# A change to a kernel

A Trainium2 kernel in Tile. Each change is traced through the code before it is run; then its result is given, and at the end why.

## The inputs

From the reference program:

~~~python
D_MODEL = 1024
BATCH = 1
SEQ = 256
DEPTH = 2
D_MIX = D_MODEL
CONV_CH = D_MIX // 2
SGU_CH = D_MIX - CONV_CH
CONV_GROUPS = 8
SGU_HEADS = 4
SGU_HEAD_DIM = SGU_CH // SGU_HEADS
CONV_WIDTH = 31
CHUNK = 128
D_IN = 2 * CONV_CH + 2 * SGU_CH
D_FF = 2816
N_EXPERTS = 8
TOP_K = 2
N_DENSE = (DEPTH + 1) // 2
N_MOE = DEPTH // 2
EPS = 1e-6
kernel_name = "hybrid_conv_gmlp_moe_block"
_drawn_inputs = setup_inputs
def setup_inputs(seed: int = 0) -> dict:
    key = jax.random.key(seed)
    ks = jax.random.split(key, 24)
    nrm = lambda k, shp, s: jax.random.normal(k, shp, jnp.float32) * s
    L = DEPTH
    return {
        "x": nrm(ks[0], (BATCH, SEQ, D_MODEL), 1.0),
        "norm_mix": 1.0 + nrm(ks[1], (L, D_MODEL), 0.05),
        "w_in": nrm(ks[2], (L, D_MODEL, D_IN), D_MODEL ** -0.5),
        "conv_w": nrm(ks[3], (L, CONV_WIDTH, 1, CONV_CH), CONV_WIDTH ** -0.5),
        "conv_b": nrm(ks[4], (L, CONV_CH), 0.02),
        "conv_ng": 1.0 + nrm(ks[5], (L, CONV_CH), 0.05),
        "conv_nb": nrm(ks[6], (L, CONV_CH), 0.02),
        "sgu_ng": 1.0 + nrm(ks[7], (L, SGU_CH), 0.05),
        "sgu_nb": nrm(ks[8], (L, SGU_CH), 0.02),
        "sgu_w": nrm(ks[9], (L, SGU_HEADS, CHUNK, CHUNK), CHUNK ** -0.5),
        "sgu_b": 1.0 + nrm(ks[10], (L, SGU_HEADS, CHUNK), 0.1),
        "w_out": nrm(ks[11], (L, D_MIX, D_MODEL), D_MIX ** -0.5),
        "norm_ffn": 1.0 + nrm(ks[12], (L, D_MODEL), 0.05),
        "ffn_wg": nrm(ks[13], (N_DENSE, D_MODEL, D_FF), D_MODEL ** -0.5),
        "ffn_wu": nrm(ks[14], (N_DENSE, D_MODEL, D_FF), D_MODEL ** -0.5),
        "ffn_wd": nrm(ks[15], (N_DENSE, D_FF, D_MODEL), D_FF ** -0.5),
        "moe_router": nrm(ks[16], (N_MOE, D_MODEL, N_EXPERTS), D_MODEL ** -0.5),
        "moe_wg": nrm(ks[17], (N_MOE, N_EXPERTS, D_MODEL, D_FF), D_MODEL ** -0.5),
        "moe_wu": nrm(ks[18], (N_MOE, N_EXPERTS, D_MODEL, D_FF), D_MODEL ** -0.5),
        "moe_wd": nrm(ks[19], (N_MOE, N_EXPERTS, D_FF, D_MODEL), D_FF ** -0.5),
        "norm_final": 1.0 + nrm(ks[20], (D_MODEL,), 0.05),
    }
def setup_inputs(seed=0):
    import zlib
    import numpy as np
    out = dict(_drawn_inputs(seed))
    spreads = {}
    factors = {'conv_nb': 3.632, 'sgu_nb': 3.929}
    for name, (base, spread) in spreads.items():
        noise = np.random.default_rng([zlib.crc32(name.encode()), seed]).standard_normal(out[name].shape)
        drawn = base * np.exp(spread * noise) if base else spread * noise
        out[name] = __import__('jax').numpy.asarray(drawn.astype(out[name].dtype))
    for name, factor in factors.items():
        out[name] = (out[name] * factor).astype(out[name].dtype)
    return out
~~~

## The kernel

This version passes the check below. Parts that the changes do not touch are left out, as marked.

~~~python
from contextlib import ExitStack
import concourse.bass as bass
import concourse.tile as tile
from concourse import mybir
from concourse._compat import with_exitstack
F32 = mybir.dt.float32
F32R = mybir.dt.float32r
I32 = mybir.dt.int32
AF = mybir.ActivationFunctionType
OP = mybir.AluOpType
AX = mybir.AxisListType
PSUM = bass.MemoryType.PSUM
P = 128
S = 256
NT = 2
D = 1024
KD = D // P
# ... lines 18 to 22 left out
KF = FF // P
E = 8
EPS = 1e-6
CHUNKS = [(0, 512), (512, 512), (1024, 512), (1536, 512), (2048, 512), (2560, 256)]
# ... lines 27 to 39 left out
):
    nc = tc.nc
    V = nc.vector
    A = nc.scalar
    G = nc.gpsimd
    T = nc.tensor
    consts = ctx.enter_context(tc.tile_pool(name="consts", bufs=1))
    rawp = ctx.enter_context(tc.tile_pool(name="raw", bufs=RAW_BUFS))
    splitp = ctx.enter_context(tc.tile_pool(name="split", bufs=SPLIT_BUFS))
    mmp = ctx.enter_context(tc.tile_pool(name="mm", bufs=6, space=PSUM))
    trp = ctx.enter_context(tc.tile_pool(name="tr", bufs=2, space=PSUM))
    xs = consts.tile([P, NT, D], F32, name="xs")
    xv = x[0].rearrange("(t p) d -> p t d", p=P)
    for t in range(NT):
        nc.sync.dma_start(xs[:, t], xv[:, t])
    def mm_tile(name):
        return mmp.tile([P, 512], F32, name=name, tag="mm")
    def tr_tile(name="ptr"):
        return trp.tile([P, 512], F32, name=name, tag="tr")
    units = []
    def col_units(w, c0, n, native=()):
        wv = w.rearrange("(k p) f -> p k f", p=P)
        per = 2048 // n
        ids = []
        for k0 in range(0, KD, per):
            for h in ((2,) if k0 // per in native else (0, 1)):
                ids.append(len(units))
                units.append((wv[:, k0:k0 + per, c0:c0 + n], h, n))
        return ids
    def row_units(w, k0, k1, native=False):
        wv = w.rearrange("(k p) f -> p k f", p=P)
        ids = []
        for k in range(k0, k1, 2):
            for h in ((2,) if native else (0, 1)):
                ids.append(len(units))
                units.append((wv[:, k:k + 2, :], h, D))
        return ids
    plan = {}
    for l in range(2):
        for hf in range(2):
            plan[l, "gate", hf] = col_units(w_in[l], 512 + hf * 256, 256, NATIVE[f"gate{hf}"])
            plan[l, "a", hf] = col_units(w_in[l], hf * 256, 256, NATIVE[f"a{hf}"])
        for nm, c0 in (("v", 1536), ("u", 1024)):
            plan[l, nm] = col_units(w_in[l], c0, 512, NATIVE[nm])
        plan[l, "og"] = row_units(w_out[l], 4, 8, True)
        plan[l, "oc"] = row_units(w_out[l], 0, 4, True)
        if l == 0:
            for ci, (c0, n) in enumerate(CHUNKS):
                plan["fg", ci] = col_units(ffn_wg[0], c0, n)
                plan["fu", ci] = col_units(ffn_wu[0], c0, n)
            plan["fd"] = row_units(ffn_wd[0], 0, KF)
    for e in range(E):
        for ci, (c0, n) in enumerate(CHUNKS):
            plan["mg", e, ci] = col_units(moe_wg[0, e], c0, n)
            plan["mu", e, ci] = col_units(moe_wu[0, e], c0, n)
        plan["md", e] = row_units(moe_wd[0, e], 0, KF)
    st = dict(next=0, raw=None)
    ready = {}
    def unit_next():
        i = st["next"]
        st["next"] += 1
        ap, h, n = units[i]
        if h != 1:
            st["raw"] = rawp.tile([P, 2048], F32, name="wraw")
            nc.sync.dma_start(st["raw"].rearrange("p (k f) -> p k f", f=n), ap)
        if h == 2:
            ready[i] = (st["raw"], None)
            return
        src = st["raw"][:, h * 1024:(h + 1) * 1024]
        hi = splitp.tile([P, 1024], F32R, name="whi")
        lo = splitp.tile([P, 1024], F32R, name="wlo")
        A.activation(hi, src, AF.Copy)
        V.tensor_sub(lo, src, hi.bitcast(F32))
        ready[i] = (hi, lo)
    def unit(i):
        while st["next"] <= min(i + AHEAD, len(units) - 1):
            unit_next()
        return ready.pop(i)
    bg = []
    def pump(n):
        for _ in range(min(n, len(bg))):
            bg.pop(0)()
    def passes(bank, n, w, lo, xs_, c, t, first, last):
        sl = slice(t * P, (t + 1) * P)
        if lo is None:
            T.matmul(bank, xs_[2][:, c, sl], w, start=first, stop=last)
        else:
            T.matmul(bank, xs_[0][:, c, sl], w, start=first, stop=False)
            T.matmul(bank, xs_[0][:, c, sl], lo, start=False, stop=False)
            T.matmul(bank, xs_[1][:, c, sl], w, start=False, stop=last)
    def proj(ids, n, xs_, banks, pumps=0):
        k = 0
        for i in ids:
            hi, lo = unit(i)
            for q in range((2048 if lo is None else 1024) // n):
                for t, b in enumerate(banks):
                    ws = slice(q * n, (q + 1) * n)
                    passes(b[:, :n], n, hi[:, ws], None if lo is None else lo[:, ws], xs_, k, t, k == 0, k == KD - 1)
                k += 1
            pump(pumps)
    def down(ids, k0, as_, banks, first, last, pumps=0):
        k = k0
        for j, i in enumerate(ids):
            hi, lo = unit(i)
            nq = 2 if lo is None else 1
# ... lines 145 to 160 stand in the diff
    G.memset(ident, 0.0)
    G.affine_select(out=ident, in_=ident, compare_op=OP.not_equal, fill=1.0, base=0,
                    pattern=[[-1, P]], channel_multiplier=1)
    trim = consts.tile([P, P], F32, name="trim")
    G.memset(trim, 1.0)
    G.affine_select(out=trim, in_=trim, compare_op=OP.is_ge, fill=0.0, base=0,
                    pattern=[[1, P]], channel_multiplier=-1)
    ones = consts.tile([P, P], F32, name="ones")
    G.memset(ones, 1.0)
    blk = consts.tile([P, P], F32, name="blk")
    G.memset(blk, 0.0)
    G.memset(blk[0:64, 0:64], 1.0 / 64)
    G.memset(blk[64:128, 64:128], 1.0 / 64)
    cen = consts.tile([P, P], F32, name="cen")
    V.tensor_sub(cen, ident, blk)
    setup = tc.alloc_tile_pool(name="setup", bufs=1)
    rows = setup.tile([64, P], F32, name="rows")
    nc.scalar.dma_start(rows[0:16], norm_mix.rearrange("l (k p) -> (l k) p", p=P))
    nc.scalar.dma_start(rows[16:32], norm_ffn.rearrange("l (k p) -> (l k) p", p=P))
    nc.scalar.dma_start(rows[32:40], conv_b.rearrange("l (k p) -> (l k) p", p=P))
    nc.scalar.dma_start(rows[40:48], conv_ng.rearrange("l (k p) -> (l k) p", p=P))
    nc.scalar.dma_start(rows[48:56], conv_nb.rearrange("l (k p) -> (l k) p", p=P))
    nc.scalar.dma_start(rows[56:64], sgu_b.rearrange("l h t -> (l h) t"))
    crow = setup.tile([W * NC4, 2, P], F32, name="crow")
    nc.scalar.dma_start(crow, conv_w.rearrange("l w o (k p) -> (w o k) l p", p=P))
    vt = consts.tile([P, 64], F32, name="vt")
    cwt = consts.tile([P, 2, W * NC4], F32, name="cwt")
    ps = tr_tile()
    T.transpose(ps[:, :64], rows, ident[:64, :64])
    for l in range(2):
        T.transpose(ps[:, 64 + 128 * l:64 + 128 * l + W * NC4], crow[:, l], ident[:W * NC4, :W * NC4])
    A.activation(vt, ps[:, :64], AF.Copy)
    for l in range(2):
        A.activation(cwt[:, l], ps[:, 64 + 128 * l:64 + 128 * l + W * NC4], AF.Copy)
    setup.release()
    gfin = consts.tile([P, D], F32, name="gfin")
    nc.scalar.dma_start(gfin, bass.AP(tensor=norm_final.tensor, offset=norm_final.offset, ap=[[0, P], [1, D]]))
    smallp = ctx.enter_context(tc.tile_pool(name="small", bufs=2))
    def rsqrt(o, v, n):
        t = smallp.tile([P, 16], I32, name="rs_t")
        y = smallp.tile([P, 16], F32, name="rs_y")
        z = smallp.tile([P, 16], F32, name="rs_z")
        t, y, z = t[:, :n], y[:, :n], z[:, :n]
        V.tensor_scalar(t, v.bitcast(I32), 1, None, op0=OP.logical_shift_right)
        V.tensor_scalar(y.bitcast(I32), t, -1.0, float(0x5F3759DF), op0=OP.mult, op1=OP.add)
        for i in range(3):
            V.tensor_tensor(z, y, y, op=OP.mult)
            V.scalar_tensor_tensor(z, z, -0.5, v, op0=OP.mult, op1=OP.mult)
            V.scalar_tensor_tensor(o if i == 2 else y, z, 1.5, y, op0=OP.add, op1=OP.mult)
    def rms(pool):
        sq = pool.tile([P, D], F32, name="sq_scr", tag="scr")
        ms = smallp.tile([P, NT], F32, name="ms")
        va = smallp.tile([P, NT], F32, name="rms_v")
        r = smallp.tile([P, NT], F32, name="rstd")
        for t in range(NT):
            A.activation(sq, xs[:, t], AF.Square, accum_out=ms[:, t:t + 1])
        V.tensor_scalar(va, ms, 1.0 / D, EPS, op0=OP.mult, op1=OP.add)
        rsqrt(r, va, NT)
        return r
    def transpose_pair(src, k2):
        ps = tr_tile()
        for q in range(2):
            for t in range(NT):
                T.transpose(ps[:, q * S + t * P:q * S + (t + 1) * P], src[:, t, (2 * k2 + q) * P:(2 * k2 + q + 1) * P], ident)
        return ps
    def x_transposed(pool, g0, full):
        xh = pool.tile([P, KD, S], F32R, name="xh")
        xl = pool.tile([P, KD, S], F32R, name="xl")
        xf = pool.tile([P, KD, S], F32, name="xf") if full else None
        for k2 in range(KD // 2):
            ps = transpose_pair(xs, k2)
            for q in range(2):
                k = k2 * 2 + q
                g = vt[:, g0 + k:g0 + k + 1]
                src = ps[:, q * S:(q + 1) * S]
                A.activation(xh[:, k], src, AF.Copy, scale=g)
                V.scalar_tensor_tensor(xl[:, k], src, g, xh[:, k].bitcast(F32), op0=OP.mult, op1=OP.subtract)
                if full:
                    A.activation(xf[:, k], src, AF.Copy, scale=g)
        return xh, xl, xf
    def split_ps(h, l, ps):
        A.activation(h, ps, AF.Copy)
        V.tensor_sub(l, ps, h.bitcast(F32))
    def mixer(l):
        with ExitStack() as c2:
            pool = c2.enter_context(tc.tile_pool(name=f"mix{l}", bufs=1))
            xt = x_transposed(pool, 8 * l, True)
            r = rms(pool)
# ... lines 249 to 252 left out
            for i, g in enumerate((sgu_ng, sgu_nb)):
                nc.scalar.dma_start(sgb[:, i], bass.AP(tensor=g.tensor, offset=g.offset + l * C, ap=[[0, P], [1, C]]))
            cpad = pool.tile([P, NC4, PAD + S], F32, name="cpad")
            G.memset(cpad[:, :, :PAD], 0.0)
# ... lines 257 to 260 left out
            acc = pool.tile([P, NC4, S], F32, name="acc")
            xc = pool.tile([P, NC4, S], F32, name="xc")
            sqc = pool.tile([P, NC4, S], F32, name="sqc", tag="scr")
            y = pool.tile([P, KD, S], F32, name="y")
            def taps(cc, w):
                on_act = w > 0 and w <= ACT_TAPS
                def f():
                    col = w * NC4 + cc
                    if on_act:
                        pr = pool.tile([P, 2, S], F32, name="pr", bufs=2)
                        for q in range(2):
                            A.activation(pr[:, q], cpad[:, cc + q, w:w + S], AF.Copy, scale=cwt[:, l, col + q:col + q + 1])
                        V.tensor_tensor(acc[:, cc:cc + 2], acc[:, cc:cc + 2], pr, op=OP.add)
                        return
                    for q in range(2):
                        c = cc + q
                        wv = cwt[:, l, col + q:col + q + 1]
                        src = cpad[:, c, w:w + S]
                        if w == 0:
                            V.tensor_scalar(acc[:, c], src, wv, vt[:, 32 + 4 * l + c:33 + 4 * l + c], op0=OP.mult, op1=OP.add)
                        else:
                            V.scalar_tensor_tensor(acc[:, c], src, wv, acc[:, c], op0=OP.mult, op1=OP.add)
                return f
            def conv_norm(c0, m):
                def f():
                    n = 4 * m
                    for c in range(c0, c0 + m):
                        ps = tr_tile("pcen")
                        T.matmul(ps[:, :S], cen, acc[:, c], start=True, stop=True)
                        A.activation(sqc[:, c], ps[:, :S], AF.Square)
                        A.activation(xc[:, c], ps[:, :S], AF.Copy)
                    ps = tr_tile("pvar")
                    for q in range(m):
                        for t in range(NT):
                            o = q * 4 + t * 2
                            T.matmul(ps[:, o:o + 2], sqc[:, c0 + q, t * P:(t + 1) * P], blk[:, 0:128:64], start=True, stop=True)
                    va = smallp.tile([P, 8], F32, name="cvar")
                    rs = smallp.tile([P, 8], F32, name="crs")
                    V.tensor_scalar(va[:, :n], ps[:, :n], EPS, None, op0=OP.add)
                    rsqrt(rs[:, :n], va[:, :n], n)
                    rb = smallp.tile([P, 8, 64], F32, name="crb", bufs=1)
                    A.activation(rb[:, :n], rs[:, :n, None].to_broadcast([P, n, 64]), AF.Copy)
                    ps = tr_tile("prb")
                    for q in range(m):
                        for t in range(NT):
                            o = q * 4 + t * 2
                            T.transpose(ps[:, q * S + t * P:q * S + (t + 1) * P], rb[:, o:o + 2], ident)
                    V.tensor_tensor(xc[:, c0:c0 + m], xc[:, c0:c0 + m], ps[:, :m * S].rearrange("p (c s) -> p c s", c=m), op=OP.mult)
                    for c in range(c0, c0 + m):
                        i = 4 * l + c
                        A.activation(y[:, c], xc[:, c], AF.Silu, scale=vt[:, 40 + i:41 + i], bias=vt[:, 48 + i:49 + i])
                return f
            for hf in range(2):
                cs = slice(hf * 256, (hf + 1) * 256)
                bk = [mm_tile("zg") for _ in range(NT)]
                proj(plan[l, "gate", hf], 256, xt, bk, pumps=PUMPS["g1"])
                for t in range(NT):
                    A.activation(sig[:, t, cs], bk[t][:, :256], AF.Sigmoid, scale=r[:, t:t + 1])
                bk = [mm_tile("za") for _ in range(NT)]
                proj(plan[l, "a", hf], 256, xt, bk, pumps=PUMPS["a1"])
                for t in range(NT):
                    V.scalar_tensor_tensor(cg[:, t, cs], bk[t][:, :256], r[:, t:t + 1], sig[:, t, cs], op0=OP.mult, op1=OP.mult)
                ps = transpose_pair(cg, hf)
                A.activation(cpad[:, 2 * hf:2 * hf + 2, PAD:], ps.rearrange("p (c s) -> p c s", c=2), AF.Copy)
                bg.extend(taps(2 * hf, w) for w in range(W))
                bg.append(conv_norm(2 * hf, 2))
            bk = [mm_tile("zv") for _ in range(NT)]
            proj(plan[l, "v"], 512, xt, bk, pumps=PUMPS["v"])
            for t in range(NT):
                A.activation(v[:, t], bk[t], AF.Gelu, scale=r[:, t:t + 1])
            ps = tr_tile()
            for h in range(4):
                T.transpose(ps[:, h * P:(h + 1) * P], swr[:, h], ident)
            V.tensor_tensor(wst, ps.rearrange("p (h t) -> p h t", h=4),
                            trim[:, None, :].to_broadcast([P, 4, P]), op=OP.mult)
            st6 = smallp.tile([P, 8, 6], F32, name="st6")
            mv = smallp.tile([P, 8, 2], F32, name="mv")
            for i in range(8):
                t, h = divmod(i, 4)
                V.bn_stats(st6[:, i], v[:, t, h * P:(h + 1) * P])
                V.bn_aggr(mv[:, i], st6[:, i])
            va = smallp.tile([P, 8], F32, name="vva")
            rv = smallp.tile([P, 8], F32, name="rv")
            nb = smallp.tile([P, 8], F32, name="nb")
            V.tensor_scalar(va, mv[:, :, 1], EPS, None, op0=OP.add)
            rsqrt(rv, va, 8)
            V.scalar_tensor_tensor(nb, mv[:, :, 0], -1.0, rv, op0=OP.mult, op1=OP.mult)
            for i in range(8):
                t, h = divmod(i, 4)
                A.activation(v[:, t, h * P:(h + 1) * P], v[:, t, h * P:(h + 1) * P], AF.Identity,
                             scale=rv[:, i:i + 1], bias=nb[:, i:i + 1])
            for i in range(2):
                V.tensor_tensor(v, v, sgb[:, i, None, :].to_broadcast([P, NT, C]), op=(OP.mult, OP.add)[i])
            bk = [mm_tile("zu") for _ in range(NT)]
            proj(plan[l, "u"], 512, xt, bk, pumps=PUMPS["u"])
            for t in range(NT):
                A.activation(u[:, t], bk[t], AF.Gelu, scale=r[:, t:t + 1])
            for t in range(NT):
                sp = mm_tile("sp")
                for h in range(4):
                    T.matmul(sp[:, h * P:(h + 1) * P], wst[:, h], v[:, t, h * P:(h + 1) * P], start=True, stop=True)
                for h in range(4):
                    sl = slice(h * P, (h + 1) * P)
                    V.scalar_tensor_tensor(u[:, t, sl], sp[:, sl], vt[:, 56 + 4 * l + h:57 + 4 * l + h], u[:, t, sl],
                                           op0=OP.add, op1=OP.mult)
            for c2_ in range(2):
                ps = transpose_pair(u, c2_)
                A.activation(y[:, 4 + c2_ * 2:6 + c2_ * 2], ps.rearrange("p (c s) -> p c s", c=2), AF.Copy)
            bk = [[mm_tile("wo") for _ in range(2)] for _ in range(NT)]
            down(plan[l, "og"], 4, (None, None, y), bk, True, False, pumps=PUMPS["og"])
            pump(len(bg))
            down(plan[l, "oc"], 0, (None, None, y), bk, False, True)
            for h in range(2):
                for t in range(NT):
# ... lines 375 to 381 stand in the diff
        else:
            A.activation(sg[:, :n], pg[:, :n], AF.Silu, scale=g_scale)
            V.scalar_tensor_tensor(sg[:, :n], pu[:, :n], g_scale, sg[:, :n], op0=OP.mult, op1=OP.mult)
        return sg
    def dense():
        with ExitStack() as c2:
            pool = c2.enter_context(tc.tile_pool(name="ffn", bufs=1))
            xt = x_transposed(pool, 16, False)
            r = rms(pool)
            ah = pool.tile([P, KF, S], F32R, name="ah")
            al = pool.tile([P, KF, S], F32R, name="al")
            def transposes(ci, sgs):
                c0, n = CHUNKS[ci]
                for j2 in range(n // 256):
                    ps = tr_tile()
                    for q in range(2):
                        for t in range(NT):
                            o = j2 * 256 + q * P
                            T.transpose(ps[:, q * S + t * P:q * S + (t + 1) * P], sgs[t][:, o:o + P], ident)
                    k = c0 // P + j2 * 2
                    split_ps(ah[:, k:k + 2], al[:, k:k + 2], ps.rearrange("p (c s) -> p c s", c=2))
            pend = None
            for ci, (c0, n) in enumerate(CHUNKS):
                pg = [mm_tile("pg") for _ in range(NT)]
                proj(plan["fg", ci], n, xt, pg)
                if pend is not None:
                    transposes(*pend)
                pu = [mm_tile("pu") for _ in range(NT)]
                proj(plan["fu", ci], n, xt, pu)
                pend = (ci, [act_unit(pool, n, pg[t], pu[t], r[:, t:t + 1], "sg") for t in range(NT)])
            bk = [[mm_tile("pd") for _ in range(2)] for _ in range(NT)]
            ids = plan["fd"]
            down(ids[:4], 0, (ah, al), bk, True, False)
            transposes(*pend)
            down(ids[4:], 4, (ah, al), bk, False, True)
            for h in range(2):
                for t in range(NT):
                    sl = slice(h * 512, (h + 1) * 512)
                    V.tensor_tensor(xs[:, t, sl], xs[:, t, sl], bk[t][h], op=OP.add)
    def moe():
        with ExitStack() as c2:
# ... lines 423 to 429 stand in the diff
            cint = pool.tile([P, 1], I32, name="cint")
            pool = tc.alloc_tile_pool(name="route", bufs=1)
            gffn = pool.tile([P, D], F32, name="gffn")
# ... lines 433 to 439 stand in the diff
                            pattern=[[1, E], [-1, E]], channel_multiplier=0)
            trs = pool.tile([P, P], F32, name="trs")
# ... lines 442 to 495 stand in the diff
            V.tensor_reduce(l12[:, 0], sc, axis=AX.X, op=OP.add)
            V.tensor_tensor(sc, lg, top2, op=OP.mult)
# ... lines 498 to 503 stand in the diff
            V.tensor_scalar(g12[:, 1], dl, -0.5, 0.5, op0=OP.mult, op1=OP.add)
            for t in range(NT):
                V.tensor_scalar(gate[:, t], top1[:, t], g12[:, 0, t:t + 1], None, op0=OP.mult)
                V.scalar_tensor_tensor(gate[:, t], top2[:, t], g12[:, 1, t:t + 1], gate[:, t], op0=OP.mult, op1=OP.add)
            pc = tr_tile("pcnt")
            for t in range(NT):
                T.matmul(pc[:, 0:E], ones, sel[:, t], start=(t == 0), stop=(t == NT - 1))
            cmax = pool.tile([P, 1], F32, name="cmax")
            V.tensor_reduce(cmax, pc[:, :E], axis=AX.X, op=OP.max)
# ... lines 513 to 536 stand in the diff
            al = pool.tile([P, KF, P], F32R, name="mal")
            def transposes(ci, sg):
                c0, n = CHUNKS[ci]
                m = n // P
                ps = tr_tile()
                for q in range(m):
# ... lines 543 to 590 stand in the diff
                ready.clear()
                st.update(next=0)
                ex = []
                for e in range(E):
# ... lines 595 to 626 stand in the diff
def kernel(**inputs):
    import numpy as _np
    import concourse.bacc as _bacc
    from concourse.bass_utils import run_bass_kernel_spmd as _run
    nc = _bacc.Bacc("TRN2", target_bir_lowering=False, num_devices=1)
    arrays, args = {}, []
    for name in _INS:
        a = _np.ascontiguousarray(inputs[name])
        arrays[f"in_{name}_dram"] = a
        args.append(nc.dram_tensor(f"in_{name}_dram", a.shape, mybir.dt.from_np(a.dtype), kind="ExternalInput").ap())
    for i, (shape, dtype) in enumerate(_OUTS):
        args.append(nc.dram_tensor(f"out_{i}_dram", shape, mybir.dt.from_np(_np.dtype(dtype)), kind="ExternalOutput").ap())
    with tile.TileContext(nc) as tc:
        hybrid_trunk(tc, *args)
    r = _run(nc, [arrays], core_ids=[0])
    return r.results[0]["out_0_dram"]
~~~

## The check

Each version is built for the chip and then run in the instruction-level simulator with its race detector on. The run must end, and the outputs must be finite and agree with the reference within bounds. A version can fail by a data race, a semaphore race, a deadlock, NaN or inf, wrong values, a read of memory that it has not written, or a refusal by the build. The simulator fills memory that was never written with NaN and refuses most reads of bytes that still belong to an earlier tile. Tile gives a tile its slot at its first write; tiles of one tag take their slots in the order in which the code first writes them, while other ready work may be reordered; a deadlock over slots is found when the kernel is built.

## Change 1, to the kernel above

~~~diff
--- before.py
+++ after.py
@@ -145,16 +145,17 @@
             for q in range(nq):
                 f = first and j == 0 and q == 0
                 z = last and j == len(ids) - 1 and q == nq - 1
-                for t in range(len(banks)):
-                    sl = slice(t * P, (t + 1) * P)
-                    if lo is None:
-                        seq = ((hi, as_[2][:, k, sl]),)
-                    else:
-                        seq = ((hi, as_[0][:, k, sl]), (lo, as_[0][:, k, sl]), (hi, as_[1][:, k, sl]))
-                    for pi, (w, s) in enumerate(seq):
-                        for h in range(2):
-                            o = q * D + h * 512
-                            T.matmul(banks[t][h], s, w[:, o:o + 512], start=(f and pi == 0), stop=(z and pi == len(seq) - 1))
+                for hs in (((0,), (1,)) if z else ((0, 1),)):
+                    for t in range(len(banks)):
+                        sl = slice(t * P, (t + 1) * P)
+                        if lo is None:
+                            seq = ((hi, as_[2][:, k, sl]),)
+                        else:
+                            seq = ((hi, as_[0][:, k, sl]), (lo, as_[0][:, k, sl]), (hi, as_[1][:, k, sl]))
+                        for pi, (w, s) in enumerate(seq):
+                            for h in hs:
+                                o = q * D + h * 512
+                                T.matmul(banks[t][h], s, w[:, o:o + 512], start=(f and pi == 0), stop=(z and pi == len(seq) - 1))
                 k += 1
             pump(pumps)
     ident = consts.tile([P, P], F32, name="ident")
@@ -375,7 +376,7 @@
                     sl = slice(h * 512, (h + 1) * 512)
                     V.tensor_tensor(xs[:, t, sl], xs[:, t, sl], bk[t][h], op=OP.add)
     def act_unit(pool, n, pg, pu, g_scale, name):
-        sg = pool.tile([P, 512], F32, name=name, bufs=4)
+        sg = pool.tile([P, 512], F32, name=name, tag="msg", bufs=4)
         if g_scale is None:
             A.activation(sg[:, :n], pg[:, :n], AF.Silu)
             V.tensor_tensor(sg[:, :n], sg[:, :n], pu[:, :n], op=OP.mult)
@@ -423,7 +424,7 @@
             pool = c2.enter_context(tc.tile_pool(name="moe", bufs=1))
             hh = pool.tile([P, NT, D], F32R, name="hh")
             hl = pool.tile([P, NT, D], F32R, name="hl")
-            oh = pool.tile([P, E, NT, P], F32R, name="oh")
+            oh = pool.tile([P, NT, E, P], F32R, name="oh")
             pos = pool.tile([P, NT, E], F32, name="pos")
             gate = pool.tile([P, NT, E], F32, name="gate")
             iot = pool.tile([P, P], F32, name="iot")
@@ -433,7 +434,7 @@
             nc.scalar.dma_start(gffn, bass.AP(tensor=norm_ffn.tensor, offset=norm_ffn.offset + D, ap=[[0, P], [1, D]]))
             rw = pool.tile([P, KD, E], F32, name="rw")
             nc.scalar.dma_start(rw, moe_router[0].rearrange("(k p) e -> p k e", p=P))
-            G.iota(iot, pattern=[[1, P]], base=0, channel_multiplier=0, allow_small_or_imprecise_dtypes=True)
+            G.iota(iot, pattern=[[1, P]], base=-1024, channel_multiplier=0, allow_small_or_imprecise_dtypes=True)
             tri8 = pool.tile([P, E, E], F32, name="tri8")
             G.memset(tri8, 1.0)
             G.affine_select(out=tri8, in_=tri8, compare_op=OP.is_gt, fill=0.0, base=0,
@@ -442,54 +443,60 @@
             G.memset(trs, 1.0)
             G.affine_select(out=trs, in_=trs, compare_op=OP.is_gt, fill=0.0, base=0,
                             pattern=[[1, P]], channel_multiplier=-1)
-            r = rms(pool)
-            h = pool.tile([P, NT, D], F32, name="h")
-            for t in range(NT):
-                V.scalar_tensor_tensor(h[:, t], xs[:, t], r[:, t:t + 1], gffn, op0=OP.mult, op1=OP.mult)
-                A.activation(hh[:, t], h[:, t], AF.Copy)
             ht = pool.tile([P, KD, S], F32, name="ht")
             for k2 in range(KD // 2):
-                ps = tr_tile()
+                ps = transpose_pair(xs, k2)
                 for q in range(2):
                     k = k2 * 2 + q
-                    for t in range(NT):
-                        T.transpose(ps[:, q * S + t * P:q * S + (t + 1) * P], h[:, t, k * P:(k + 1) * P], ident)
-                A.activation(ht[:, k2 * 2:k2 * 2 + 2], ps.rearrange("p (c s) -> p c s", c=2), AF.Copy)
+                    g = vt[:, 24 + k:25 + k]
+                    if k2 < 2:
+                        A.activation(ht[:, k], ps[:, q * S:(q + 1) * S], AF.Copy, scale=g)
+                    else:
+                        V.tensor_scalar(ht[:, k], ps[:, q * S:(q + 1) * S], g, None, op0=OP.mult)
             pl = tr_tile("plog")
             for t in range(NT):
                 for k in range(KD):
                     T.matmul(pl[:, t * E:(t + 1) * E], ht[:, k, t * P:(t + 1) * P], rw[:, k], start=(k == 0), stop=(k == KD - 1))
             lg = pool.tile([P, NT, E], F32, name="lg")
             V.tensor_copy(lg, pl[:, :NT * E].rearrange("p (t e) -> p t e", t=NT))
-            for t in range(NT):
-                V.tensor_sub(hl[:, t], h[:, t], hh[:, t].bitcast(F32))
+            xg_ = pool.tile([P, NT, D], F32, name="xg_")
+            r = rms(pool)
             gt = pool.tile([P, NT, E, E], F32, name="gt")
             eq = pool.tile([P, NT, E, E], F32, name="eq")
             rank = pool.tile([P, NT, E], F32, name="rank")
-            for t in range(NT):
-                other = lg[:, t, None, :].to_broadcast([P, E, E])
-                mine = lg[:, t, :, None].to_broadcast([P, E, E])
-                V.tensor_tensor(gt[:, t], other, mine, op=OP.is_gt)
-                V.tensor_tensor(eq[:, t], other, mine, op=OP.is_equal)
-                V.tensor_tensor(eq[:, t], eq[:, t], tri8, op=OP.mult)
+            other = lg[:, :, None, :].to_broadcast([P, NT, E, E])
+            mine = lg[:, :, :, None].to_broadcast([P, NT, E, E])
+            V.tensor_tensor(gt, other, mine, op=OP.is_gt)
+            V.tensor_tensor(eq, other, mine, op=OP.is_equal)
+            V.tensor_tensor(eq, eq, tri8[:, None].to_broadcast([P, NT, E, E]), op=OP.mult)
             V.tensor_tensor(gt, gt, eq, op=OP.add)
             V.tensor_reduce(rank, gt, axis=AX.X, op=OP.add)
             top1 = pool.tile([P, NT, E], F32, name="top1")
             top2 = pool.tile([P, NT, E], F32, name="top2")
             sel = pool.tile([P, NT, E], F32, name="sel")
             V.tensor_scalar(sel, rank, 2.0, None, op0=OP.is_lt)
-            V.tensor_scalar(top1, rank, 1.0, None, op0=OP.is_lt)
-            V.tensor_sub(top2, sel, top1)
             pp = tr_tile("ppos")
             T.matmul(pp[:, 0:E], trs, sel[:, 0], start=True, stop=True)
             T.matmul(pp[:, E:2 * E], ones, sel[:, 0], start=True, stop=False)
             T.matmul(pp[:, E:2 * E], trs, sel[:, 1], start=False, stop=True)
-            V.tensor_scalar(pos, sel, -1024.0, 1024.0, op0=OP.mult, op1=OP.add)
-            V.tensor_tensor(pos, pos, pp[:, :2 * E].rearrange("p (t e) -> p t e", t=NT), op=OP.add)
-            def one_hot(e, dst):
-                for t in range(NT):
-                    V.tensor_scalar(dst[:, t], iot, pos[:, t, e:e + 1], None, op0=OP.is_equal)
-            one_hot(0, oh[:, 0])
+            V.scalar_tensor_tensor(pos, sel, -1024.0, pp[:, :2 * E].rearrange("p (t e) -> p t e", t=NT), op0=OP.mult, op1=OP.add)
+            def one_hot(e0):
+                for t in range(NT):
+                    V.tensor_tensor(oh[:, t, e0:e0 + 2], iot[:, None, :].to_broadcast([P, 2, P]),
+                                    pos[:, t, e0:e0 + 2, None].to_broadcast([P, 2, P]), op=OP.is_equal)
+            one_hot(0)
+            for hf in range(2):
+                cs = slice(hf * 512, (hf + 1) * 512)
+                for t in range(NT):
+                    V.tensor_tensor(xg_[:, t, cs], xs[:, t, cs], gffn[:, cs], op=OP.mult)
+            for hf in range(2):
+                cs = slice(hf * 512, (hf + 1) * 512)
+                for t in range(NT):
+                    A.activation(hh[:, t, cs], xg_[:, t, cs], AF.Copy, scale=r[:, t:t + 1])
+                    V.scalar_tensor_tensor(hl[:, t, cs], xg_[:, t, cs], r[:, t:t + 1], hh[:, t, cs].bitcast(F32),
+                                           op0=OP.mult, op1=OP.subtract)
+            V.tensor_scalar(top1, rank, 1.0, None, op0=OP.is_lt)
+            V.tensor_sub(top2, sel, top1)
             sc = pool.tile([P, NT, E], F32, name="sc")
             l12 = pool.tile([P, 2, NT], F32, name="l12")
             V.tensor_tensor(sc, lg, top1, op=OP.mult)
@@ -498,6 +505,7 @@
             V.tensor_reduce(l12[:, 1], sc, axis=AX.X, op=OP.add)
             dl = pool.tile([P, NT], F32, name="dl")
             V.tensor_sub(dl, l12[:, 0], l12[:, 1])
+            V.tensor_tensor(dl, dl, r, op=OP.mult)
             A.activation(dl, dl, AF.Tanh, scale=0.5)
             g12 = pool.tile([P, 2, NT], F32, name="g12")
             V.tensor_scalar(g12[:, 0], dl, 0.5, 0.5, op0=OP.mult, op1=OP.add)
@@ -513,24 +521,25 @@
             V.tensor_copy(cint, cmax)
             pool.release()
             pool = c2.enter_context(tc.tile_pool(name="experts", bufs=1))
-            def gather(ohe):
-                xh = pool.tile([P, KD, P], F32R, name="xgh", bufs=2)
-                xl = pool.tile([P, KD, P], F32R, name="xgl", bufs=2)
-                for src, dst in ((hh, xh), (hl, xl)):
-                    for k4 in range(2):
+            def gather(e0):
+                xh = pool.tile([P, KD, 2 * P], F32R, name="xgh")
+                xl = pool.tile([P, KD, 2 * P], F32R, name="xgl")
+                for k2 in range(KD // 2):
+                    for src, dst in ((hh, xh), (hl, xl)):
                         ps = tr_tile("pgat")
-                        for q in range(4):
-                            k = k4 * 4 + q
+                        for q in range(2):
+                            k = k2 * 2 + q
                             for t in range(NT):
-                                T.matmul(ps[:, q * P:(q + 1) * P], src[:, t, k * P:(k + 1) * P], ohe[:, t],
+                                T.matmul(ps[:, q * 256:(q + 1) * 256], src[:, t, k * P:(k + 1) * P],
+                                         oh[:, t, e0:e0 + 2].rearrange("p e s -> p (e s)"),
                                          start=(t == 0), stop=(t == NT - 1))
-                        A.activation(dst[:, k4 * 4:k4 * 4 + 4], ps.rearrange("p (k s) -> p k s", k=4), AF.Copy)
+                        A.activation(dst[:, k2 * 2:k2 * 2 + 2], ps.rearrange("p (k s) -> p k s", k=2), AF.Copy)
                 return xh, xl
-            def back(ohe):
-                pt = pool.tile([P, NT, P], F32R, name="pt", bufs=2)
+            def back(e, tag="pt"):
+                pt = pool.tile([P, NT, P], F32R, name=tag, tag=tag, bufs=2 if tag == "pt" else 1)
                 ps = tr_tile("ppt")
                 for t in range(NT):
-                    T.transpose(ps[:, t * P:(t + 1) * P], ohe[:, t].bitcast(F32), ident)
+                    T.transpose(ps[:, t * P:(t + 1) * P], oh[:, t, e].bitcast(F32), ident)
                 A.activation(pt, ps[:, :S].rearrange("p (t s) -> p t s", t=NT), AF.Copy)
                 return pt
             ah = pool.tile([P, KF, P], F32R, name="mah")
@@ -543,48 +552,20 @@
                     T.transpose(ps[:, q * P:(q + 1) * P], sg[:, q * P:(q + 1) * P], ident)
                 k = c0 // P
                 split_ps(ah[:, k:k + m], al[:, k:k + m], ps[:, :n].rearrange("p (c s) -> p c s", c=m))
-            def combine(e, pd, pt):
+            def combine(e, pd, pt, after=None):
                 oh_ = pool.tile([P, 2, 512], F32R, name="eoh")
                 ol_ = pool.tile([P, 2, 512], F32R, name="eol")
                 for h2 in range(2):
                     split_ps(oh_[:, h2], ol_[:, h2], pd[h2])
-                for h2 in range(2):
-                    for t in range(NT):
+                for t in range(NT):
+                    for h2 in range(2):
                         ps = tr_tile("pcomb")
                         T.matmul(ps, pt[:, t], oh_[:, h2], start=True, stop=False)
                         T.matmul(ps, pt[:, t], ol_[:, h2], start=False, stop=True)
                         sl = slice(h2 * 512, (h2 + 1) * 512)
                         V.scalar_tensor_tensor(xs[:, t, sl], ps, gate[:, t, e:e + 1], xs[:, t, sl], op0=OP.mult, op1=OP.add)
-            xg = gather(oh[:, 0])
-            prev = None
-            for e in range(E):
-                xh, xl = xg
-                pend = None
-                for ci, (c0, n) in enumerate(CHUNKS):
-                    pg = mm_tile("mpg")
-                    proj(plan["mg", e, ci], n, (xh, xl), [pg])
-                    if pend is not None:
-                        transposes(*pend)
-                    if ci == 0:
-                        pt = back(oh[:, e])
-                        if prev is not None:
-                            combine(*prev)
-                            prev = None
-                    pu = mm_tile("mpu")
-                    proj(plan["mu", e, ci], n, (xh, xl), [pu])
-                    pend = (ci, act_unit(pool, n, pg, pu, None, "msg"))
-                    if ci == 2 and e + 1 < E:
-                        one_hot(e + 1, oh[:, e + 1])
-                pd = [mm_tile("mpd") for _ in range(2)]
-                ids = plan["md", e]
-                down(ids[:4], 0, (ah, al), [pd], True, False)
-                transposes(*pend)
-                down(ids[4:16], 4, (ah, al), [pd], False, False)
-                if e + 1 < E:
-                    xg = gather(oh[:, e + 1])
-                down(ids[16:], 16, (ah, al), [pd], False, True)
-                prev = (e, pd, pt)
-            combine(*prev)
+                    if after is not None:
+                        after(t)
             def second_half():
                 V.tensor_scalar(pos, pos, -128.0, None, op0=OP.add)
                 units.clear()
@@ -595,32 +576,75 @@
                     g = [(col_units(moe_wg[0, e], c0, n), col_units(moe_wu[0, e], c0, n)) for c0, n in CHUNKS]
                     ex.append((g, row_units(moe_wd[0, e], 0, KF)))
                 for e in range(E):
-                    one_hot(e, oh[:, e])
-                    xh, xl = gather(oh[:, e])
-                    pt = back(oh[:, e])
+                    if e % 2 == 0:
+                        one_hot(e)
+                        xg2 = gather(e)
+                    pt = back(e, "pt2")
                     for ci, (c0, n) in enumerate(CHUNKS):
                         pg = mm_tile("mpg")
-                        proj(ex[e][0][ci][0], n, (xh, xl), [pg])
+                        proj(ex[e][0][ci][0], n, slots(xg2, e), [pg])
                         pu = mm_tile("mpu")
-                        proj(ex[e][0][ci][1], n, (xh, xl), [pu])
+                        proj(ex[e][0][ci][1], n, slots(xg2, e), [pu])
                         transposes(ci, act_unit(pool, n, pg, pu, None, "msg"))
                     pd = [mm_tile("mpd") for _ in range(2)]
                     down(ex[e][1], 0, (ah, al), [pd], True, True)
                     combine(e, pd, pt)
+            def slots(xg, e):
+                o = (e % 2) * P
+                return tuple(v[:, :, o:o + P] for v in xg)
+            xg = gather(0)
+            prev = None
+            for e in range(E):
+                xt = slots(xg, e)
+                pend = None
+                for ci, (c0, n) in enumerate(CHUNKS):
+                    pg = mm_tile("mpg")
+                    proj(plan["mg", e, ci], n, xt, [pg])
+                    if pend is not None:
+                        transposes(*pend)
+                    if ci == 0:
+                        pt = back(e)
+                        if prev is not None:
+                            combine(*prev)
+                            prev = None
+                    pu = mm_tile("mpu")
+                    proj(plan["mu", e, ci], n, xt, [pu])
+                    pend = (ci, act_unit(pool, n, pg, pu, None, "msg"))
+                    if ci == 2 and e % 2 and e + 1 < E:
+                        one_hot(e + 1)
+                pd = [mm_tile("mpd") for _ in range(2)]
+                ids = plan["md", e]
+                down(ids[:4], 0, (ah, al), [pd], True, False)
+                transposes(*pend)
+                down(ids[4:16], 4, (ah, al), [pd], False, False)
+                if e % 2 and e + 1 < E:
+                    xg = gather(e + 1)
+                down(ids[16:], 16, (ah, al), [pd], False, True)
+                prev = (e, pd, pt)
             cnt = nc.values_load(cint[0:1, 0:1], min_val=0, max_val=S)
             with tc.If(cnt > P):
                 second_half()
+            ov = out[0].rearrange("(t p) d -> p t d", p=P)
+            def finish(t):
+                ms = smallp.tile([P, 2], F32, name="fms")
+                va = smallp.tile([P, 2], F32, name="fva")
+                rf = smallp.tile([P, 1], F32, name="frs")
+                for h2 in range(2):
+                    sl = slice(h2 * 512, (h2 + 1) * 512)
+                    sq = pool.tile([P, 512], F32, name="fsq", tag="msg", bufs=4)
+                    A.activation(sq, xs[:, t, sl], AF.Square, accum_out=ms[:, h2:h2 + 1])
+                V.tensor_scalar(va[:, 0:1], ms[:, 0:1], 1.0 / D, EPS, op0=OP.mult, op1=OP.add)
+                V.scalar_tensor_tensor(va[:, 1:2], ms[:, 1:2], 1.0 / D, va[:, 0:1], op0=OP.mult, op1=OP.add)
+                rsqrt(rf, va[:, 1:2], 1)
+                for h2 in range(2):
+                    sl = slice(h2 * 512, (h2 + 1) * 512)
+                    V.scalar_tensor_tensor(xs[:, t, sl], xs[:, t, sl], rf, gfin[:, sl], op0=OP.mult, op1=OP.mult)
+                    nc.sync.dma_start(ov[:, t, sl], xs[:, t, sl])
+            combine(*prev, after=finish)
     mixer(0)
     dense()
     mixer(1)
     moe()
-    with tc.tile_pool(name="fin", bufs=1) as pool:
-        r = rms(pool)
-        y = pool.tile([P, NT, D], F32, name="y")
-        ov = out[0].rearrange("(t p) d -> p t d", p=P)
-        for t in range(NT):
-            V.scalar_tensor_tensor(y[:, t], xs[:, t], r[:, t:t + 1], gfin, op0=OP.mult, op1=OP.mult)
-            nc.sync.dma_start(ov[:, t], y[:, t])
 _INS = ["x", "norm_mix", "w_in", "conv_w", "conv_b", "conv_ng", "conv_nb", "sgu_ng", "sgu_nb", "sgu_w", "sgu_b",
         "w_out", "norm_ffn", "ffn_wg", "ffn_wu", "ffn_wd", "moe_router", "moe_wg", "moe_wu", "moe_wd", "norm_final"]
 _OUTS = [((1, S, D), "float32")]
~~~

### Trace

1. Hunks in order.
- `down`: on the last slice (`z`) the loop runs h=0 for every t, then h=1. Banks are `banks[t][h]`.
- `act_unit`: every tile gets `tag="msg"`, 4 buffers.
- `oh` becomes `[P, NT, E, P]`; `iot` gets base -1024.
- Router: `ht` comes from raw `xs` times `vt[:, 24+k]`; `r`, `hh` and `hl` come later, `hh` and `hl` through `xg_`; ranks run over both t at once; `pos` is one instruction; `one_hot` covers two experts.
- `dl` is multiplied by `r`.
- `gather` serves an expert pair, `xgh`/`xgl` one buffer each; `back` takes a tag.
- `combine` loops t outermost, with an `after` hook.
- Expert loop: gather every second expert. The last `combine` moves behind the `If`, and `finish` replaces the final norm.

2. `down`. In the MoE call, banks=[pd] and z holds on the last slice of `ids[16:]`. The order is h=0 for pi=0,1,2, then h=1 for the same. `stop=(z and pi == len(seq) - 1)` closes each bank once. `start=(f and pi == 0)` needs j=0 and q=0 of a first call, which is not the z slice in any printed call. Each `banks[t][h]` is its own 512-column fp32 tile, a whole 2 KiB bank, so reading h=0 while h=1 accumulates touches different banks.

3. `vt` columns. `rows[16:32]` holds norm_ffn as (l k), so l=1 is 24 to 31, and `vt[:, 24 + k:25 + k]` for k=0..7 matches. `V.tensor_scalar(ht[:, k], ps[...], g, ...)` has one PSUM tensor input and one SBUF pointer scalar, which is legal. `transpose_pair(xs, k2)` puts k2*2+q at column q*S, as the consumer reads it.

4. Are ranks still right without r? Logits are now the old ones divided by a positive per-token r, so order within a token is unchanged. The gate needs the real difference: `V.tensor_tensor(dl, dl, r, op=OP.mult)` restores it, both `[P, NT]`. `r` is written by `rms` before its uses, and `rstd` is not allocated again in the printed MoE lines.

5. Shapes of the ranks. `other` is `[P,2,8,8]` with free steps 8,0,1; `mine` has 8,1,0; `tri8[:, None]` has 0,8,1. That is three free dimensions. The Trainium skill's VectorE operand page names the tensor-tensor layout as three 3-D patterns and counts partitions separately elsewhere, so they fit. `tri8` and `lg` are both written earlier. `top1`/`top2` move below but precede their readers `sc` and `gate`; `sel` does not need them.

6. `pos` by numbers. A selected token with prefix count 5 gets -1024+5=-1019, and iota runs -1024..-897, so slot 5. An unselected token gets a count 0..255, never in that range. Count 130 gives -894: no match in the first half; after `pos - 128` it is -1022, slot 2. Count 5 becomes -1147 and an unselected one at least -128: no match. All are exact in fp32. The instruction has one PSUM input, `pp`, read after its matmuls.

7. `one_hot(0)` writes `oh[:, t, 0:2]` as `[P,2,P]` from broadcasts of the same shape. `gather(0)` reads `oh[:, t, 0:2]` flattened: 256 contiguous columns. Output `ps[:, q*256:(q+1)*256]` for q=0,1 fills 512 fp32, one bank. The start for q=1 clears the bits of the bank, but q=0 has already had both its t matmuls, and by the PSUM page of the Trainium skill only bits are cleared, not data. Copying to `dst[:, k2*2:k2*2+2]` as k=2, s=256 matches.

8. `hh`/`hl`: `xg_` halves are written for both hf and t before the second loop reads them; hh = round(xg_·r), hl = xg_·r - hh. All four quarters of each t are covered. `xg_` replaces `h` at the same 8 KiB.

9. Pair schedule. e=0: `xt` columns 0..127, no gather at its end. e=1: columns 128..255; at ci=2 `one_hot(2)` writes oh 2 and 3; after `down(ids[4:16])` `gather(2)`. Does one buffer of `xgh` lock? The last reader of the old pair is the `mu` projection of chunk 5 of e=1, earlier on the PE than the gather matmuls, so the slot is freed without needing later work. e=7: `e + 1 < E` is false, nothing gathered. `back(e)` reads `oh[:, t, e]`, written by then. Memory: 8 KiB once instead of 4 KiB twice; `pt2` adds 1 KiB over two t of 128 words at one buffer, small growth.

10. The late `combine(*prev)`. It keeps pd of expert 7 (two `mm` tiles) and its `pt` alive across the `If`. Can `second_half` starve? `mm` has 6 slots: two held, four left. Per expert it needs pg and pu, freed by `act_unit`, then two pd, freed by its own `combine`. Peak four at most. A strict rotation would come back to the held slots and wait for a release that only follows the `If`; but slots come from a free pool, so the four others serve. `pt` is also kept apart, since `back(e, "pt2")` has its own single buffer, freed by the same iteration's `combine`. `eoh`/`eol` have one buffer each and are first written in code order, so expert 7's copies come after those of the `If`.

11. Does `second_half` damage what expert 7 still needs? It rewrites `oh`, `pos`, `xgh`, `mah`; expert 7's combine reads `pt`, pd, `gate`, `xs`. Apart from `xs`, to which both add, none overlap. `xs` updates add in another order, same sum. The units reset occurs at trace time after all main units are consumed.

12. `slots` is defined after `second_half` but before its call, so the name resolves. `proj` with one bank uses t=0, columns 0..127 of the 128-wide slice.

13. `finish(t)` follows both h2 of `combine` for that t. `ms[:, 0:1]` and `ms[:, 1:2]` are both written by accumulators; va column 0 = ms0/D+EPS, column 1 = ms1/D + column 0; `rsqrt(rf, va[:, 1:2], 1)` writes `[P,1]`. In t=0, the scaling touches `xs[:, 0]` only, while t=1's combine still writes `xs[:, 1]`. Then `ov[:, t, sl]` is stored from each written half, covering all four pieces. `fsq` shares `msg`, whose earlier tiles have been transposed; width 512 fits. `pool` here is the experts pool, still open. `gfin` is loaded at the start.

14. In `combine`, `pcomb` has two `tr` banks, alternating; each closes with the `ol_` matmul before VectorE reads it. The `finish` instructions use no PSUM.

15. Weighing: no wrong index, unwritten byte or illegal operand was found. The riskiest new access is expert 7's pd kept across `second_half`; six `mm` slots with a peak of four beside the held two close it, given free-pool allocation. If slots rotated instead, a build deadlock would be the failure. A near-tie in the router flipping through changed rounding is remote. The forecast is that the version passes.

Verdict before the run: it passes the check (chance of passing: 81 in 100).

### Result

The version deadlocked.

~~~text
DeadlockException: Deadlock detected!
Tile mpg_10259 (needed by I-10200, BassTileConditionalBlock from kernel.py::625) is waiting for a slot of tag 'mm' of pool 'mm' (bufs=6); only 2 of that tag's slots are held (by mpd_9953, mpd_9954), but this control-flow block can't start until as many are free as its body uses.
If the tiles on a line above must be live at the same time, raise bufs= for their tag or give some of them another tag.
  line 663, in kernel: with tile.TileContext(nc) as tc:
~~~

## Trying a fix

The message says that the conditional block (line 625) waits for `mm` slots for `mpg_10259`. Tag `mm` has 6, and `mpd_9953` and `mpd_9954` hold 2. These are expert 7's `pd`, kept in `prev`: their only readers are in `combine(*prev, after=finish)`, placed after `with tc.If(cnt > P):`. The block starts only when its body's slots are free together, and 6 - 2 = 4 do not suffice. The block waits for `pd`, whose release follows the block. Step 10's peak of four does not match the reservation made here. A repair must finish reading `pd` before the block. Copying it to tiles kept across would need new SBUF tags, so running `combine` first is the smaller cure. `finish` must stay behind, since `second_half` also adds to `xs`.

~~~diff
--- before.py
+++ after.py
@@ -622,4 +622,5 @@
                 down(ids[16:], 16, (ah, al), [pd], False, True)
                 prev = (e, pd, pt)
+            combine(*prev)
             cnt = nc.values_load(cint[0:1, 0:1], min_val=0, max_val=S)
             with tc.If(cnt > P):
@@ -641,5 +642,6 @@
                     V.scalar_tensor_tensor(xs[:, t, sl], xs[:, t, sl], rf, gfin[:, sl], op0=OP.mult, op1=OP.mult)
                     nc.sync.dma_start(ov[:, t, sl], xs[:, t, sl])
-            combine(*prev, after=finish)
+            for t in range(NT):
+                finish(t)
     mixer(0)
     dense()
~~~

Both `mpd` tiles now have all their readers before the conditional, so all six `mm` slots can be free at its start. Expert 7's `pt`, `eoh` and `eol` are released there too. No tile or space is added, and `finish` still reads `xs` after every addition. The remaining risk is a fault in the new router, pair gather or final norm that the deadlock hid, since the simulator had not run. That risk is modest. Chance of passing: 88 in 100.

The patched version passed the check.

The pass confirms that the deadlock is gone and that no second fault showed; the patched version was not run on a chip. The patch cures the fault for the check: no `mm` tile crosses the block. The fix's sentence "A repair must finish reading `pd` before the block" is too strict: the message also names more buffers or another tag. More buffers do not fit, since `mm` with six and `tr` with two already take all eight PSUM banks; another tag would have to take its banks from those eight, and that was not tried. It gives up the interleaving of `finish(0)` with the last `combine` for t=1 and leaves the `after` hook without a caller. The tag `pt2` is no longer needed for a live `pt`. No hunk was tested alone.

## Why change 1 failed

The rule that decides the case is printed in the message: a control-flow block starts only when as many slots of a tag are free as its body uses. The body writes 14 `mm` tiles per expert, 112 over eight; its exact claim is not printed, but exceeds four and is at most six. The first kernel was protected because its `combine(*prev)` stood before the `If`.

On a chip. The build stops while the instructions are being ordered, so no program exists and nothing reaches a chip.

The trace in hindsight. Step 10 went wrong. It asked the right question, "Can `second_half` starve?", and closed it with "slots come from a free pool, so the four others serve". That counts live tiles as if the body's instructions took slots one by one, while the `If` is scheduled as one unit.

Its "Peak four at most" is loose even as a count of live tiles: `pg` and `pu` are consumed by `act_unit` before the two `pd` are needed, so two live tiles suffice in turn, yet that minimum does not decide the block's claim. The step also saw that `pt` was kept apart by the tag `pt2`; nothing similar was done for `mm`. Its note that expert 7's `eoh` and `eol` come after those of the `If` was right, but should have been read as holding `pd` until after the block. Step 15 repeats the closure.

Step 8 has a harmless miscount: "All four quarters of each t" should be two halves of each t, four pieces over both; the coverage it concludes is right.

To carry over. When a consumer is moved past an `If` block, list every tile it keeps live across the block and compare the remaining free slots of each tag with what the block's body uses of that tag as a whole (at most the tag's `bufs`, since the first kernel and the patched version pass with the same 112 `mm` tiles in the body and six slots), not with the body's peak of live tiles.
